# A change to a kernel

A Trainium2 kernel in Tile. Each change is traced through the code before it is run; then its result is given, and at the end why.

## The inputs

From the reference program:

~~~python
D_MODEL = 1024
BATCH = 1
SEQ = 256
DEPTH = 2
HEAD_DIM = 64
NSA_HEADS = 8
NSA_KV_HEADS = 2
NSA_GROUP = NSA_HEADS // NSA_KV_HEADS
RET_HEADS = 8
CMP_BLOCK = 32
CMP_STRIDE = 16
CMP_HIDDEN = 256
SEL_BLOCK = 64
N_SELECT = 16
N_LOCAL_SEL = 2
WINDOW = 512
Q_BLOCK = 128
RET_CHUNK = 128
D_FF = 3584
N_EXPERTS = 8
TOP_K = 2
PLE_DIM = 256
EPS = 1e-6
NEG_INF = -1e30
BIG = 1e9
N_DENSE = (DEPTH + 1) // 2
N_MOE = DEPTH // 2
NSA_Q_COLS = NSA_HEADS * HEAD_DIM
NSA_KV_COLS = NSA_KV_HEADS * HEAD_DIM
NSA_GATE_COLS = 3 * NSA_HEADS
RET_COLS = RET_HEADS * HEAD_DIM
SPLIT_SIZES = (NSA_Q_COLS,) + (NSA_KV_COLS,) * 6 + (NSA_GATE_COLS,) + (RET_COLS,) * 4
IN_COLS = NSA_Q_COLS + 6 * NSA_KV_COLS + NSA_GATE_COLS + 4 * RET_COLS
MIX_WIDTH = NSA_Q_COLS + RET_COLS
kernel_name = "hybrid_nsa_retention_moe_ple"
_drawn_inputs = setup_inputs
def setup_inputs(seed: int = 0) -> dict:
    key = jax.random.key(seed)
    k = jax.random.split(key, 21)
    nrm = lambda kk, shape, scale: jax.random.normal(kk, shape, jnp.float32) * scale
    gain = lambda kk, shape: 1.0 + 0.01 * jax.random.normal(kk, shape, jnp.float32)
    return {
        "x": nrm(k[0], (BATCH, SEQ, D_MODEL), 1.0),
        "p": nrm(k[1], (DEPTH, BATCH, SEQ, PLE_DIM), 1.0),
        "w_in": nrm(k[2], (DEPTH, D_MODEL, IN_COLS), D_MODEL ** -0.5),
        "w_out": nrm(k[3], (DEPTH, MIX_WIDTH, D_MODEL), MIX_WIDTH ** -0.5),
        "g_mix": gain(k[4], (DEPTH, D_MODEL)),
        "g_ffn": gain(k[5], (DEPTH, D_MODEL)),
        "g_ple": gain(k[6], (DEPTH, D_MODEL)),
        "g_final": gain(k[7], (D_MODEL,)),
        "cmp_pos": nrm(k[8], (DEPTH, 2, CMP_BLOCK, HEAD_DIM), 0.1),
        "cmp_w1": nrm(k[9], (DEPTH, 2, CMP_BLOCK, HEAD_DIM, CMP_HIDDEN), (CMP_BLOCK * HEAD_DIM) ** -0.5),
        "cmp_w2": nrm(k[10], (DEPTH, 2, CMP_HIDDEN, HEAD_DIM), CMP_HIDDEN ** -0.5),
        "ret_gn": gain(k[11], (DEPTH, RET_COLS)),
        "ffn_gate": nrm(k[12], (N_DENSE, D_MODEL, D_FF), D_MODEL ** -0.5),
        "ffn_up": nrm(k[13], (N_DENSE, D_MODEL, D_FF), D_MODEL ** -0.5),
        "ffn_down": nrm(k[14], (N_DENSE, D_FF, D_MODEL), D_FF ** -0.5),
        "moe_router": nrm(k[15], (N_MOE, D_MODEL, N_EXPERTS), D_MODEL ** -0.5),
        "moe_gate": nrm(k[16], (N_MOE, N_EXPERTS, D_MODEL, D_FF), D_MODEL ** -0.5),
        "moe_up": nrm(k[17], (N_MOE, N_EXPERTS, D_MODEL, D_FF), D_MODEL ** -0.5),
        "moe_down": nrm(k[18], (N_MOE, N_EXPERTS, D_FF, D_MODEL), D_FF ** -0.5),
        "ple_proj": nrm(k[19], (DEPTH, PLE_DIM, D_MODEL), PLE_DIM ** -0.5),
        "ple_gate": nrm(k[20], (DEPTH, D_MODEL, D_MODEL), D_MODEL ** -0.5),
    }
def setup_inputs(seed=0):
    import zlib
    import numpy as np
    out = dict(_drawn_inputs(seed))
    spreads = {}
    factors = {'g_ple': 200.0, 'g_final': 188.901, 'ret_gn': 10.033, 'g_ffn': 5.103, 'cmp_pos': 3.239}
    for name, (base, spread) in spreads.items():
        noise = np.random.default_rng([zlib.crc32(name.encode()), seed]).standard_normal(out[name].shape)
        drawn = base * np.exp(spread * noise) if base else spread * noise
        out[name] = __import__('jax').numpy.asarray(drawn.astype(out[name].dtype))
    for name, factor in factors.items():
        out[name] = (out[name] * factor).astype(out[name].dtype)
    return out
~~~

## The kernel

This version passes the check below. Parts that the changes do not touch are left out, as marked.

~~~python
from contextlib import ExitStack
import numpy as np
import concourse.bass as bass
import concourse.tile as tile
from concourse import mybir
from concourse._compat import with_exitstack
F32 = mybir.dt.float32
F32R = mybir.dt.float32r
I32 = mybir.dt.int32
AF = mybir.ActivationFunctionType
ALU = mybir.AluOpType
AX = mybir.AxisListType
S, D, FF, NE, PLE = 256, 1024, 3584, 8, 256
DEPTH = 2
KC = D // 128
NT = S // 128
FCH = FF // 512
CAP = 128
# ... lines 19 to 69 left out
    at, o = {}, 0
    for n in names:
        at[n] = (o, o + small[n].shape[1])
# ... lines 73 to 75 left out
def trunk(ctx: ExitStack, tc: tile.TileContext, a, cst, at, out, stop=None):
    nc = tc.nc
    ctx.enter_context(nc.allow_non_contiguous_dma(reason="strided parameter loads")) if hasattr(
        nc, "allow_non_contiguous_dma") else None
    base = ctx.enter_context(tc.tile_pool(name="base", bufs=1))
    rawp = ctx.enter_context(tc.tile_pool(name="rawp", bufs=RAWS))
    hip = ctx.enter_context(tc.tile_pool(name="hip", bufs=PARTS))
    lop = ctx.enter_context(tc.tile_pool(name="lop", bufs=PARTS))
    nrm = ctx.enter_context(tc.tile_pool(name="nrm", bufs=1))
    small = ctx.enter_context(tc.tile_pool(name="small", bufs=2))
    psw = ctx.enter_context(tc.tile_pool(name="psw", bufs=4, space=bass.MemoryType.PSUM))
    psa = ctx.enter_context(tc.tile_pool(name="psa", bufs=4, space=bass.MemoryType.PSUM))
    def bank(n=512):
        w = psw.tile([128, 512], F32, name="w")
        return w
    def acc():
        w = psa.tile([128, 512], F32, name="acc")
        return w
    h = base.tile([128, NT, D], F32, name="h")
    pack = base.tile([128, cst["pack"].shape[1]], F32, name="pack")
    K = {n: pack[:, o0:o1] for n, (o0, o1) in at.items()}
    ident = K["ident"]
# ... lines 98 to 108 left out
    def rest_in(N):
# ... lines 110 to 113 left out
        rows = nrm.tile([128, 128], F32, name="junk")
# ... lines 115 to 118 left out
    def transpose_rows(rows):
        pg = bank()
# ... lines 121 to 124 left out
    marks = {}
    def load(src, shape, pool=rawp, size=2048):
        n = shape[0] * shape[1]
        raw = pool.tile([128, size], F32, name="raw")
        v = raw[:, :n].rearrange("p (a b) -> p a b", b=shape[1])
        nc.sync.dma_start(v, src)
        return raw, v
# ... lines 132 to 137 left out
    def split(raw, shape, cuts=2, behind=(), pools=(hip, lop)):
        n = shape[0] * shape[1]
        m = raw.shape[1]
        hi = pools[0].tile([128, m], F32R, name="hi")
        lo = pools[1].tile([128, m], F32R, name="lo")
        for j in range(cuts):
            c = slice(j * n // cuts, (j + 1) * n // cuts)
            b = behind[j] if j < len(behind) else (None, None)
            order(nc.scalar.copy(hi[:, c], raw[:, c]), b[0])
            order(nc.vector.tensor_tensor(lo[:, c], raw[:, c], hi[:, c].bitcast(F32), op=ALU.subtract), b[1])
        return tuple(x[:, :n].rearrange("p (a b) -> p a b", b=shape[1]) for x in (hi, lo))
    def weights(src, shape, cuts=2, behind=()):
        raw, _ = load(src, shape)
        return split(raw, shape, cuts, behind)
    def part(w, kk, cols=slice(None)):
        return pair(w, slice(None), kk, cols)
    def mm3(o, l, r, start, stop, skip=False, behind=None):
        order(nc.tensor.matmul(o, l[0], r[0], start=start, stop=False, skip_group_check=skip), behind)
        nc.tensor.matmul(o, l[0], r[1], start=False, stop=False, skip_group_check=skip)
        nc.tensor.matmul(o, l[1], r[0], start=False, stop=stop, skip_group_check=skip)
    def pair(x, *ix):
        return x[0].__getitem__(ix), x[1].__getitem__(ix)
# ... lines 160 to 167 left out
        for _ in range(3):
# ... lines 169 to 172 left out
    class Norm:
        def __init__(self, src):
            self.src = src
            self.g = nrm.tile([128, D], F32, name="gb")
# ... lines 177 to 181 left out
        def half(self, t, n):
            if self.x is None:
                self.x = nrm.tile([128, NT, D], F32, name="xn")
            ns = slice(n * 512, (n + 1) * 512)
            marks["x"] = nc.vector.tensor_tensor(self.x[:, t, ns], h[:, t, ns], self.g[:, ns], op=ALU.mult)
            junk = nrm.tile([128, 512], F32, name="junk")
            nc.scalar.activation(junk, h[:, t, ns], AF.Square, scale=1.0 / 32.0, accum_out=self.ss[:, t, n:n + 1])
        def begin(self):
            self.hi = nrm.tile([128, KC, S], F32R, name="xhi")
            self.lo = nrm.tile([128, KC, S], F32R, name="xlo")
            return self.hi, self.lo
        def tile(self, t):
            q = slice(t * 128, (t + 1) * 128)
            for b in range(KC // 4):
                p = bank()
                for j in range(4):
                    k = 4 * b + j
                    nc.tensor.transpose(p[:, j * 128:(j + 1) * 128], self.x[:, t, k * 128:(k + 1) * 128], ident)
                pv = p.rearrange("p (k s) -> p k s", k=4)
                ks = slice(4 * b, 4 * b + 4)
                nc.scalar.copy(self.hi[:, ks, q], pv)
                nc.vector.tensor_tensor(self.lo[:, ks, q], pv, self.hi[:, ks, q].bitcast(F32), op=ALU.subtract)
        def factors(self, t, times=()):
            x, y, w, v = (small.tile([128, 1], F32, name="r1_" + c) for c in "xywv")
            it = small.tile([128, 1], I32, name="r1_i")
            ss = self.ss[:, t]
            nc.vector.scalar_tensor_tensor(x, ss[:, 0:1], EPS, ss[:, 1:2], op0=ALU.add, op1=ALU.add)
            nc.vector.tensor_scalar(it, x.bitcast(I32), 1, None, op0=ALU.arith_shift_right)
            nc.vector.tensor_scalar(y.bitcast(I32), it, -1.0, float(0x5f3759df), op0=ALU.mult, op1=ALU.add)
            nc.vector.scalar_tensor_tensor(w, y, y, x, op0=ALU.mult, op1=ALU.mult)
            nc.vector.scalar_tensor_tensor(y, w, -3.0, y, op0=ALU.add, op1=ALU.mult)
            nc.vector.scalar_tensor_tensor(w, y, y, x, op0=ALU.mult, op1=ALU.mult)
            nc.vector.scalar_tensor_tensor(v, w, -40.0 / 3.0, w, op0=ALU.add, op1=ALU.mult)
            nc.vector.scalar_tensor_tensor(y, v, 80.0, y, op0=ALU.add, op1=ALU.mult)
            r = small.tile([128, 1 + len(times)], F32, name=f"r{t}")
            for j, c in enumerate((1.0,) + tuple(times)):
                nc.vector.tensor_scalar(r[:, j:j + 1], y, c * -3.0 / 256.0, None, op0=ALU.mult)
            return [r[:, j:j + 1] for j in range(1 + len(times))]
    def along(rs):
# ... lines 221 to 225 left out
        R = nrm.tile([128, S], F32, name="R")
        nc.vector.tensor_copy(R, p[:, 0:S])
        return R
    def to_pair(pool, src, shape, name, bufs=None):
        hi = pool.tile(shape, F32R, name=name + "h", bufs=bufs)
        lo = pool.tile(shape, F32R, name=name + "l", bufs=bufs)
        nc.scalar.copy(hi, src)
        nc.vector.tensor_tensor(lo, src, hi.bitcast(F32), op=ALU.subtract)
        return hi, lo
    def accumulate(src, nk, lhs, finish, early=None):
        po = [[acc(), acc()] for t in range(NT)]
# ... lines 237 to 241 left out
        held = []
        for u in range(nu):
            w = weights(src(u), (2, 1024))
            held.append((u, w))
            if u < nu - 2 and not (early and u == 0):
                for t in range(NT):
                    if early and t:
                        early()
                        early = None
# ... lines 251 to 262 left out
    def residual(N, rs=None):
        def finish(t, n, p):
            hs = h[:, t, n * 512:(n + 1) * 512]
# ... lines 266 to 271 left out
    def mixer(i, pool, N, after, between, then):
# ... lines 273 to 303 left out
        R = along(rs)
        w = cols(512, 512)
        pk = [bank(), bank()]
        pk = [pk[c // 2][:, (c % 2) * 256:(c % 2 + 1) * 256] for c in (2, 3, 0, 1)]
# ... lines 308 to 310 left out
        for kv in range(2):
# ... lines 312 to 315 left out
            for g in range(2):
                for par in range(2):
                    sp = pk[2 + kv][g * 64:(g + 1) * 64, 0:1]
                    ap = bass.AP(tensor=sp.tensor, offset=sp.offset + par, ap=[sp.ap[0], [2, 16], [16, 15]])
                    dst = b[par * 64:(par + 1) * 64, :, g * 16:g * 16 + 15]
# ... lines 321 to 324 left out
        for br, src in ((2, pk[0]), (1, pk[1])):
# ... lines 326 to 341 left out
        for kv in range(2):
            pu = acc()
            wv = a["cmp_w1"][i, kv].rearrange("(j a) d n -> (a d) j n", a=2)
            for u in range(2):
                raw, v = load(wv[:, 8 * u:8 * u + 8, :], (8, 256))
# ... lines 347 to 368 left out
        gates = pool.tile([128, NT, 24], F32, name="gates")
# ... lines 370 to 372 left out
        nc.vector.tensor_scalar(gates, gates, 1.0, None, op0=ALU.add)
# ... lines 374 to 411 left out
        nc.scalar.activation(lcv, lcv, AF.Exp, scale=-1.0)
# ... lines 413 to 424 left out
        for t in range(NT):
            nk = 128 * (t + 1)
            po = acc()
            pov = po.rearrange("p (c q) -> p c q", c=4)
            for bi, br in enumerate((2, 1)):
                for g in range(2):
                    P = pool.tile([128, 4, nk], F32, name="P", bufs=3)
                    mn = small.tile([128, 4], F32, name="mn")
                    sm = small.tile([128, 4], F32, name="sm")
# ... lines 434 to 451 left out
                    for kc in range(t + 1):
                        pp = acc()
                        for c in range(4):
                            nc.tensor.transpose(pp[:, c * 128:(c + 1) * 128], P[:, c, kc * 128:(kc + 1) * 128], ident)
                        pT = pool.tile([128, 512], F32, name="pT", bufs=2)
                        if (g + kc) % 2:
                            nc.vector.tensor_copy(pT, pp)
                        else:
                            nc.scalar.copy(pT, pp)
                        nc.tensor.matmul(po[g * 64:(g + 1) * 64, :], vsw[:, kc, br - 1, g * 64:(g + 1) * 64], pT,
                                         start=(bi == 0 and kc == 0), stop=False, tile_position=(0, 64 * g),
                                         skip_group_check=True)
            if t == 0:
                ppt = acc()
                for t2 in range(NT):
                    nc.tensor.transpose(ppt[:, t2 * 128:(t2 + 1) * 128], lc[:, t2].rearrange("p c g n -> p (c g n)"), ident)
                pcT = pool.tile([128, NT, 128], F32, name="us0")
                nc.scalar.copy(pcT.rearrange("p t q -> p (t q)"), ppt[:, 0:256])
# ... lines 470 to 473 left out
            nc.scalar.copy(mn_[0], pov)
            nc.vector.tensor_tensor(mn_[1], pov, mn_[0].bitcast(F32), op=ALU.subtract)
            mns.append(mn_)
        wq = cols(1816, 512)
        wb = [bank(), bank()]
        proj_t(wq, [(wb[c // 2][:, (c % 2) * 256:(c % 2 + 1) * 256], slice(c * 128, (c + 1) * 128), c % 2 == 0)
                    for c in range(4)])
        qrT = pool.tile([128, 4, S], F32, name="qrT")
        for c2 in range(2):
            nc.scalar.copy(qrT[:, 2 * c2:2 * c2 + 2].rearrange("p c s -> p (c s)"), wb[c2])
        wk = cols(2328, 512)
        wb = [bank(), bank()]
        proj_t(wk, [(wb[c // 2][:, (c % 2) * 256:(c % 2 + 1) * 256], slice(c * 128, (c + 1) * 128), c % 2 == 0)
                    for c in range(4)])
        krT = nrm.tile([128, 4, S], F32, name="gb")
        for c2 in range(2):
            nc.scalar.copy(krT[:, 2 * c2:2 * c2 + 2].rearrange("p c s -> p (c s)"), wb[c2])
        wg_ = cols(2840, 512)
        wb = [bank(), bank()]
        jobs = [(wb[t], slice(0, 512), t, True) for t in range(2)]
        proj(wg_, jobs, (0,))
        proj(wg_, jobs, (1,), qk)
        sg = pool.tile([128, NT, 512], F32, name="qT")
        for t in range(NT):
            th = pool.tile([128, 512], F32, name="th")
            nc.scalar.activation(th, wb[t], AF.Tanh, scale=f[t][2])
            nc.vector.scalar_tensor_tensor(sg[:, t], th, 1.0, wb[t], op0=ALU.add, op1=ALU.mult)
        dec = nrm.tile([128, 2048], F32, name="xn")
# ... lines 502 to 504 left out
        for s in range(2):
            p = acc()
# ... lines 507 to 511 left out
        for c2 in range(2):
            for s in range(2):
                p = acc()
                pw = p.rearrange("p (c n) -> p c n", c=2)
                for j in range(2):
                    c = 2 * c2 + j
                    nc.tensor.matmul(pw[:, j], krT[s * 64:(s + 1) * 64, c, 0:128], qrT[s * 64:(s + 1) * 64, c, :],
                                     start=True, stop=True)
                dc = dv[:, s, 2 * c2:2 * c2 + 2]
# ... lines 521 to 523 left out
        for t in range(NT):
            p = acc()
            for hd in range(8):
                c, s = hd // 2, hd % 2
                e = slice(hd * 64, hd * 64 + 64)
# ... lines 529 to 533 left out
            nc.vector.tensor_reduce(mu, pw, axis=AX.X, op=ALU.add)
            nc.vector.tensor_scalar(mu, mu, 1.0 / 64, None, op0=ALU.mult)
            ce = cens[:, t]
            nc.vector.tensor_tensor(ce, pw, mu[:, :, None].to_broadcast([128, 8, 64]), op=ALU.subtract)
            sq = pool.tile([128, 8, 64], F32, name="th")
            nc.scalar.activation(sq, ce, AF.Square, scale=f[t][3])
            nc.vector.tensor_reduce(var[:, t], sq, axis=AX.X, op=ALU.add)
            cen.append(ce)
        mr_ = [pool.tile([128, 4, S], F32R, name=z) for z in ("vr", "xs")]
        wo = a["w_out"][i].rearrange("(k p) n -> p k n", p=128)
        prod = accumulate(lambda u: wo[:, 2 * u:2 * u + 2, :], KC,
                            lambda k, t: (pair(mns[t], slice(None), k) if k < 4 else
                                          pair(mr_, slice(None), k - 4, slice(t * 128, (t + 1) * 128))),
                            residual(after()))
        next(prod)
        next(prod)
        for t in range(NT):
# ... lines 551 to 555 left out
            nc.vector.tensor_tensor(cf, cf, sg[:, t], op=ALU.mult)
            p = bank()
            for c in range(4):
                nc.tensor.transpose(p[:, c * 128:(c + 1) * 128], cf[:, c * 128:(c + 1) * 128], ident)
            pw = p.rearrange("p (c q) -> p c q", c=4)
            q = slice(t * 128, (t + 1) * 128)
            for c in range(4):
                g = gT[:, 4 * i + c:4 * i + c + 1]
                nc.scalar.activation(mr_[0][:, c, q], pw[:, c], AF.Copy, scale=g)
                marks["mr"] = nc.vector.scalar_tensor_tensor(mr_[1][:, c, q], pw[:, c], g, mr_[0][:, c, q].bitcast(F32),
                                                              op0=ALU.mult, op1=ALU.subtract)
        for _ in prod:
            pass
    def dense(i, pool, keep, N, after):
# ... lines 570 to 573 left out
        wg = a["ffn_gate"][f].rearrange("(k p) n -> p k n", p=128)
        wu = a["ffn_up"][f].rearrange("(k p) n -> p k n", p=128)
        wd = a["ffn_down"][f].rearrange("(k p) n -> p k n", p=128)
        def up(m):
            pb = {}
            for nm, src in (("g", wg), ("u", wu)):
                pb[nm] = [bank(), bank()]
                for u in range(2):
                    w = weights(src[:, 4 * u:4 * u + 4, m * 512:(m + 1) * 512], (4, 512))
                    for c in range(4):
                        o = pb[nm][c // 2][:, (c % 2) * 256:(c % 2 + 1) * 256]
                        for kk in range(4):
                            mm3(o, part(w, kk, slice(c * 128, (c + 1) * 128)),
                                pair(x, slice(None), 4 * u + kk), start=(u == 0 and kk == 0 and c % 2 == 0),
                                stop=(u == 1 and kk == 3), skip=True)
                if not R:
                    scales()
            hs = []
            for c2 in range(2):
                sg = pool.tile([128, 512], F32, name="fs", bufs=2)
                nc.vector.tensor_tensor(sg.rearrange("p (c s) -> p c s", c=2), pb["g"][c2].rearrange("p (c s) -> p c s", c=2),
                                        R[0][:, None, :].to_broadcast([128, 2, S]), op=ALU.mult)
                nc.scalar.activation(sg, sg, AF.Silu)
                pr = pool.tile([128, 512], F32, name="fp", bufs=2)
                nc.vector.tensor_tensor(pr, sg, pb["u"][c2], op=ALU.mult)
                hs.append(to_pair(pool, pr, [128, 512], "fh", bufs=4))
            return hs
        H, rs, R = {}, [], []
        def scales():
            rs.extend(N.factors(t)[0] for t in range(NT))
            R.append(along(rs))
        def lhs(k, t):
            o = (k % 2) * 256 + t * 128
            return pair(H[k // 4][(k // 2) % 2], slice(None), slice(o, o + 128))
        down = accumulate(lambda u: wd[:, 2 * u:2 * u + 2, :], 4 * FCH, lhs, residual(after(), rs))
        for m in range(FCH):
            H[m] = up(m)
            if m:
                next(down)
                next(down)
        pp = ple_proj(i, pool, keep)
        for _ in down:
            pass
        return pp
    def ple_proj(i, pool, keep, name="pT", bufs=1):
        pin = nrm.tile([128, NT, PLE], F32, name="junk")
        nc.sync.dma_start(pin, a["p"][i, 0].rearrange("(t p) d -> p t d", p=128))
        pb = bank()
        for c in range(2):
            for t in range(NT):
                nc.tensor.transpose(pb[:, c * 256 + t * 128:c * 256 + (t + 1) * 128],
                                    pin[:, t, c * 128:(c + 1) * 128], ident)
        pT = to_pair(pool, pb, [128, 512], name, bufs)
        w = weights(a["ple_proj"][i].rearrange("(k p) n -> p k n", p=128), (2, 1024))
        pp = keep.tile([128, NT, D], F32, name="pp")
        for t in range(NT):
            for n in range(2):
                o = bank()
                for kk in range(2):
                    mm3(o, pair(pT, slice(None), slice(kk * 256 + t * 128, kk * 256 + (t + 1) * 128)),
                        part(w, kk, slice(n * 512, (n + 1) * 512)), start=(kk == 0), stop=(kk == 1))
                nc.scalar.activation(pp[:, t, n * 512:(n + 1) * 512], o, AF.Copy, scale=0.5)
        return pp
    def ple(i, pool, N, pp, after):
        x = N.begin()
        N.tile(0)
        nxt = after()
        rs = []
        def second():
            N.tile(1)
# ... lines 644 to 650 stand in the diff
            nc.vector.tensor_tensor(hs, hs, g, op=ALU.add)
            nxt.half(t, n)
        for _ in accumulate(lambda u: wg[:, 2 * u:2 * u + 2, :], KC,
                            lambda k, t: pair(x, slice(None), k, slice(t * 128, (t + 1) * 128)), finish, second):
            pass
    def moe(i, pool, N, N2, aside):
        f = i // 2
        xhi = nrm.tile([128, NT, D], F32R, name="xhi")
        xlo = nrm.tile([128, NT, D], F32R, name="xlo")
        rs = []
# ... lines 661 to 674 stand in the diff
            for b in range(KC // 4):
                p = bank()
# ... lines 677 to 683 stand in the diff
            marks["lT"] = nc.scalar.copy(lT[:, q], pl[0:NE, q])
            rs.append(N.factors(t)[0])
            plt.append(bank()[:, 0:NE])
# ... lines 687 to 695 stand in the diff
            nc.vector.tensor_tensor(c2, other, mine, op=ALU.is_equal)
            nc.vector.tensor_tensor(c2, c2, tie, op=ALU.mult)
            nc.vector.tensor_tensor(c1, c1, c2, op=ALU.add)
            nc.vector.tensor_reduce(rk, c1, axis=AX.X, op=ALU.add)
            marks["sel"] = nc.vector.tensor_scalar(sel[:, t], rk, 1.5, None, op0=ALU.is_lt)
            pp = bank()[:, 0:NE]
            nc.tensor.matmul(pp, tri[:, 0], sel[:, t], start=True, stop=(t == 0))
            if t:
                nc.tensor.matmul(pp, tri[:, 1], sel[:, 0], start=False, stop=True)
            nc.vector.scalar_tensor_tensor(pos[:, t], pp, 1.0, sel[:, t].bitcast(F32), op0=ALU.add, op1=ALU.mult)
            nc.vector.tensor_scalar(pos[:, t], pos[:, t], -1.0, None, op0=ALU.add)
        pc = bank()[:, 0:NE]
        for t in range(NT):
            nc.tensor.matmul(pc, tri[:, 1], sel[:, t], start=(t == 0), stop=(t == NT - 1))
        nc.vector.tensor_reduce(ovi, pc, axis=AX.X, op=ALU.max)
# ... lines 711 to 717 stand in the diff
            nc.vector.tensor_reduce(mx, lg, axis=AX.X, op=ALU.max)
            nc.vector.tensor_tensor(gate, lg, mx[:, :, None].to_broadcast([128, NT, NE]), op=ALU.subtract)
            nc.scalar.activation(gate, gate, AF.Exp)
            nc.vector.tensor_tensor(gate, gate, sel.bitcast(F32), op=ALU.mult)
            nc.vector.tensor_reduce(mx, gate, axis=AX.X, op=ALU.add)
            nc.vector.reciprocal(mx, mx)
            nc.vector.tensor_tensor(gate, gate, mx[:, :, None].to_broadcast([128, NT, NE]), op=ALU.mult)
            for t in range(NT):
# ... lines 726 to 909 stand in the diff
    def row(name, i):
        return a[name][i:i + 1, :]
    box = {"mix": Norm(row("g_mix", 0))}
    residual_in(box["mix"])
    rows = []
    nc.sync.dma_start(rt, a["moe_router"][0].rearrange("(k p) e -> p k e", p=128))
    def later(key, src):
        def make():
            box[key] = Norm(src).gains()
            return box[key]
        return make
    for i in range(DEPTH):
        with tc.tile_pool(name="mixp", bufs=1) as pool:
            N = box["mix"]
            mixer(i, pool, N, later("ffn", row("g_ffn", i)),
                  (lambda: rows.append(rest_in(N))) if i == 0 else lambda: None,
                  (lambda: transpose_rows(rows[0])) if i == 0 else lambda: None)
        if stop == f"mix{i}":
            return finish()
        with ExitStack() as ctx1:
            def open_pool(name):
                return ctx1.enter_context(tc.tile_pool(name=name, bufs=1))
            if i % 2 == 0:
                keep = open_pool("keep")
                with tc.tile_pool(name="ffnp", bufs=1) as pool:
                    pp = dense(i, pool, keep, box["ffn"], later("ple", row("g_ple", i)))
            else:
                pool = open_pool("moep")
                kept = []
                later("ple", row("g_ple", i))()
                moe(i, pool, box["ffn"], box["ple"], lambda xp: kept.append(ple_proj(i, xp, pool, "fh", 2)))
# ... lines 941 to 947 stand in the diff
    N = box["mix"]
    for t in range(NT):
        r = N.factors(t)[0]
        for n in range(2):
            y = N.x[:, t, n * 512:(n + 1) * 512]
            if n:
                nc.vector.tensor_scalar(y, y, r, None, op0=ALU.mult)
            else:
                nc.scalar.activation(y, y, AF.Copy, scale=r)
            nc.sync.dma_start(out[0, t * 128:(t + 1) * 128, n * 512:(n + 1) * 512], y)
def arrays_of(inputs):
    a = {n: np.ascontiguousarray(v) for n, v in inputs.items()}
    o = np.cumsum((0, 512) + (128,) * 6 + (24,) + (512,) * 4)
    q, kc, vc, ks, vs, kw, vw, gl, qr, kr, vr, gr = (a["w_in"][:, :, o[j]:o[j + 1]] for j in range(12))
    q = q.reshape(DEPTH, D, 2, 4, 64).transpose(0, 1, 3, 2, 4).reshape(DEPTH, D, 512)
    a["w_in"] = np.concatenate((vr, kw, ks, kc, vc, q, vs, vw, gl, qr, kr, gr), axis=2)
    w = a["w_out"].copy()
    w[:, :512] = a["w_out"][:, :512].reshape(DEPTH, 2, 4, 64, D).transpose(0, 2, 1, 3, 4).reshape(DEPTH, 512, D)
    a["w_out"] = w
    return a
def build(nc, a, stop=None):
    feed = {}
    def dram(name, v):
        feed[name] = v
        return nc.dram_tensor(name, v.shape, mybir.dt.from_np(v.dtype), kind="ExternalInput").ap()
    args = {n: dram("in_" + n, v) for n, v in a.items()}
    cs, at = shape_constants()
    cst = {n: dram("cst_" + n, v) for n, v in cs.items()}
    out = nc.dram_tensor("out_y", (1, S, D), F32, kind="ExternalOutput").ap()
    with tile.TileContext(nc) as tc:
        trunk(tc, args, cst, at, out, stop=stop)
    return feed
def kernel(**inputs):
    import concourse.bacc as bacc
    from concourse.bass_utils import run_bass_kernel_spmd
    nc = bacc.Bacc("TRN2", target_bir_lowering=False, num_devices=1)
    feed = build(nc, arrays_of(inputs))
    r = run_bass_kernel_spmd(nc, [feed], core_ids=[0])
    return r.results[0]["out_y"]
~~~

## The check

Each version is built for the chip and then run in the instruction-level simulator with its race detector on. The run must end, and the outputs must be finite and agree with the reference within bounds. A version can fail by a data race, a semaphore race, a deadlock, NaN or inf, wrong values, a read of memory that it has not written, or a refusal by the build. The simulator fills memory that was never written with NaN and refuses most reads of bytes that still belong to an earlier tile. Tile gives a tile its slot at its first write; tiles of one tag take their slots in the order in which the code first writes them, while other ready work may be reordered; a deadlock over slots is found when the kernel is built.

## Change 1, to the kernel above

~~~diff
--- before.py
+++ after.py
@@ -644,7 +644,7 @@
             rs.extend(N.factors(t, (0.5,)) for t in range(NT))
         wg = a["ple_gate"][i].rearrange("(k p) n -> p k n", p=128)
         def finish(t, n, p):
-            g = pool.tile([128, 512], F32, name="pg", bufs=2)
+            g = pool.tile([128, 512], F32, name="fs", bufs=2)
             nc.scalar.activation(g, p, AF.Tanh, scale=rs[t][1])
             nc.vector.scalar_tensor_tensor(g, g, 1.0, pp[:, t, n * 512:(n + 1) * 512], op0=ALU.add, op1=ALU.mult)
             hs = h[:, t, n * 512:(n + 1) * 512]
@@ -661,14 +661,13 @@
         gates = pool.tile([128, NT, NE, 2], F32, name="gate")
         pos = pool.tile([128, NT, NE], F32, name="pos")
         ovi = pool.tile([128, 1], I32, name="ovi")
-        rtr = ExitStack()
-        rp = rtr.enter_context(tc.tile_pool(name="rtr", bufs=1))
         pl = acc()
         sel = pool.tile([128, NT, NE], F32R, name="sel")
         lg = pool.tile([128, NT, NE], F32, name="lg")
-        lT = rp.tile([NE, S], F32, name="lT")
+        lT = nrm.tile([NE, S], F32, name="R")
         tie = K["tie"].rearrange("p (e f) -> p e f", f=NE)
         plt = []
+        cmp = pool.tile([128, NT, 3, NE, NE], F32, name="pp")
         for t in range(NT):
             q = slice(t * 128, (t + 1) * 128)
             xt = []
@@ -677,7 +676,7 @@
                 for j in range(4):
                     k = 4 * b + j
                     nc.tensor.transpose(p[:, j * 128:(j + 1) * 128], N.x[:, t, k * 128:(k + 1) * 128], ident)
-                xt.append(rp.tile([128, 4, 128], F32, name="xft", bufs=4))
+                xt.append(pool.tile([128, 4, 128], F32, name=("fs", "fhh")[t], bufs=2))
                 marks["xt"] = nc.scalar.copy(xt[b].rearrange("p j s -> p (j s)"), p)
             for k in range(KC):
                 nc.tensor.matmul(pl[0:NE, q], rt[:, k, :], xt[k // 4][:, k % 4], start=(k == 0), stop=(k == KC - 1))
@@ -687,9 +686,7 @@
             nc.tensor.transpose(plt[t], lT[:, q], ident[0:NE, 0:NE])
         for t in range(NT):
             nc.vector.tensor_scalar(lg[:, t], plt[t], rs[t], None, op0=ALU.mult)
-            c1 = rp.tile([128, NE, NE], F32, name="c1", bufs=2)
-            c2 = rp.tile([128, NE, NE], F32, name="c2", bufs=2)
-            rk = rp.tile([128, NE], F32, name="rk", bufs=2)
+            c1, c2, rk = cmp[:, t, 0], cmp[:, t, 1], cmp[:, t, 2, 0]
             mine = lg[:, t, :, None].to_broadcast([128, NE, NE])
             other = lg[:, t, None, :].to_broadcast([128, NE, NE])
             nc.vector.tensor_tensor(c1, other, mine, op=ALU.is_gt)
@@ -711,7 +708,6 @@
         for t in range(NT):
             nc.scalar.copy(xhi[:, t], N.x[:, t])
             nc.vector.tensor_tensor(xlo[:, t], N.x[:, t], xhi[:, t].bitcast(F32), op=ALU.subtract)
-        rtr.close()
         def weigh():
             gate = gates[:, :, :, 0]
             mx = pool.tile([128, NT], F32, name="mx")
@@ -726,184 +722,196 @@
                 nc.vector.tensor_copy(gates[:, t, :, 1], rs[t].to_broadcast([128, NE]))
         wg, wu = (a[n][f].rearrange("e (k p) n -> e p k n", p=128) for n in ("moe_gate", "moe_up"))
         wd = a["moe_down"][f].rearrange("e (k p) n -> e p k n", p=128)
-        def experts(shift, xp, nb):
-            def select(e2):
-                sm = xp.tile([128, NT, 2, 128], F32R, name="selm")
+        xp = pool
+        def select(e2):
+            sm = xp.tile([128, NT, 2, 128], F32R, name="selm")
+            for t in range(NT):
+                for j in range(2):
+                    nc.vector.tensor_scalar(sm[:, t, j], K["slots"], pos[:, t, 2 * e2 + j:2 * e2 + j + 1], None, op0=ALU.is_equal)
+            xg = [[xp.tile([128, KC, 128], F32R, name="xg" + z, bufs=3) for z in "hl"] for j in range(2)]
+            return [sm, None, None, xg]
+        def factors(e2, G):
+            sm = G[0]
+            G[2] = gs = xp.tile([128, 2, 3], F32, name="gs", bufs=2)
+            p = bank()
+            for j in range(2):
                 for t in range(NT):
-                    for j in range(2):
-                        e = 2 * e2 + j
-                        if shift:
-                            nc.vector.tensor_scalar(sm[:, t, j], K["slots"], float(shift), pos[:, t, e:e + 1],
-                                                    op0=ALU.add, op1=ALU.is_equal)
-                        else:
-                            marks["selm"] = nc.vector.tensor_scalar(sm[:, t, j], K["slots"], pos[:, t, e:e + 1], None, op0=ALU.is_equal)
-                xg = [[xp.tile([128, KC, 128], F32R, name="xg" + z, bufs=3) for z in "hl"] if not shift else None for j in range(2)]
-                return [sm, None, None, xg]
-            def factors(e2, G):
-                sm = G[0]
-                G[2] = gs = xp.tile([128, 2, 3], F32, name="gs", bufs=nb)
+                    nc.tensor.matmul(p[:, 2 * j:2 * j + 2], sm[:, t, j].bitcast(F32), gates[:, t, 2 * e2 + j],
+                                     start=(t == 0), stop=(t == NT - 1))
+            nc.vector.tensor_copy(gs[:, :, 0:2], p[:, 0:4].rearrange("p (j c) -> p j c", j=2))
+            nc.vector.tensor_tensor(gs[:, :, 2], gs[:, :, 0], gs[:, :, 1], op=ALU.mult)
+        def back(G):
+            sm = G[0]
+            G[1] = sT = xp.tile([128, 2, S], F32R, name="selt")
+            p = bank()
+            for j in range(2):
+                for t in range(NT):
+                    nc.tensor.transpose(p[:, j * 256 + t * 128:j * 256 + (t + 1) * 128], sm[:, t, j].bitcast(F32), ident)
+            nc.scalar.copy(sT.rearrange("p j s -> p (j s)"), p)
+        def gather(G, k2, both=False):
+            sm, _, _, xg = G
+            for v, src in enumerate((xhi, xlo)):
                 p = bank()
+                for kk in range(2):
+                    k = 2 * k2 + kk
+                    for t in range(NT):
+                        nc.tensor.matmul(p[:, kk * 256:(kk + 1) * 256], src[:, t, k * 128:(k + 1) * 128],
+                                         sm[:, t].rearrange("p j s -> p (j s)"), start=(t == 0), stop=(t == NT - 1))
+                pk = p.rearrange("p (k j s) -> p k j s", k=2, j=2)
                 for j in range(2):
-                    for t in range(NT):
-                        nc.tensor.matmul(p[:, 2 * j:2 * j + 2], sm[:, t, j].bitcast(F32), gates[:, t, 2 * e2 + j],
-                                         start=(t == 0), stop=(t == NT - 1))
-                nc.vector.tensor_copy(gs[:, :, 0:2], p[:, 0:4].rearrange("p (j c) -> p j c", j=2))
-                nc.vector.tensor_tensor(gs[:, :, 2], gs[:, :, 0], gs[:, :, 1], op=ALU.mult)
-            def back(G):
-                sm = G[0]
-                G[1] = sT = xp.tile([128, 2, S], F32R, name="selt")
+                    dst = xg[j][v][:, 2 * k2:2 * k2 + 2]
+                    if both and v:
+                        nc.vector.tensor_copy(dst, pk[:, :, j])
+                    else:
+                        nc.scalar.copy(dst, pk[:, :, j])
+        early = [((None, marks["mr"]),) * 2, ((marks["xt"], marks["x"]), (marks["lT"], marks["sel"])),
+                 ((marks["lT"], marks["sel"]),) * 2]
+        cuts = [1]
+        def stretches(src, rows, n):
+            a = 2048 // n
+            for u in range(rows // a):
+                w = weights(src[:, a * u:a * u + a, :], (a, n), *((2, early.pop(0)) if early else (cuts[0],)))
+                for kk in range(a):
+                    yield a * u + kk, part(w, kk)
+        def column(src, e, m, xg):
+            o = bank()
+            for k, w in stretches(src[e, :, :, m * 512:(m + 1) * 512], KC, 512):
+                mm3(o, pair(xg[e % 2], slice(None), k), w, start=(k == 0), stop=(k == KC - 1))
+            return o
+        def turn(sg):
+            p = bank()
+            for c in range(4):
+                nc.tensor.transpose(p[:, c * 128:(c + 1) * 128], sg[:, c * 128:(c + 1) * 128], ident)
+            return to_pair(xp, p, [128, 512], "fh", bufs=2)
+        def down(e, m, hT, pd):
+            for c, w in stretches(wd[e, :, 4 * m:4 * m + 4, :], 4, D):
+                for n in range(2):
+                    mm3(pd[n], pair(hT, slice(None), slice(c * 128, (c + 1) * 128)),
+                        pair(w, slice(None), slice(n * 512, (n + 1) * 512)),
+                        start=(m == 0 and c == 0), stop=(m == FCH - 1 and c == 3))
+        def leave(p, g, y):
+            nc.scalar.activation(y[0], p, AF.Copy, scale=g)
+            nc.vector.scalar_tensor_tensor(y[1], p, g, y[0].bitcast(F32), op0=ALU.mult, op1=ALU.subtract)
+        def scatter(st, y, hs):
+            p = bank()[:, 0:hs.shape[-1]]
+            nc.tensor.matmul(p, st, y[0], start=True, stop=False)
+            nc.tensor.matmul(p, st, y[1], start=False, stop=True)
+            nc.vector.tensor_tensor(hs, p, hs, op=ALU.add)
+        def tiles(e, y, sT, after=None):
+            for t in range(NT):
+                for n in range(2):
+                    scatter(sT[:, e % 2, t * 128:(t + 1) * 128], y[n], h[:, t, n * 512:(n + 1) * 512])
+                    if after is not None:
+                        after(t, n)
+        def spill():
+            sm = xp.tile([128, NT, 2, 128], F32R, name="selm")
+            st = nrm.tile([128, S], F32R, name="R")
+            gs = xp.tile([128, 2, 3], F32, name="gs", bufs=2)
+            xg = nrm.tile([128, 2, KC, 128], F32R, name="xn")
+            wt = xp.tile([128, 4, 512], F32R, name="pp")
+            sg = xp.tile([128, 512], F32, name="fs", bufs=2)
+            fh = [xp.tile([128, 512], F32R, name="fh" + z, bufs=2) for z in "hl"]
+            raw, w, y = wt[:, 0].bitcast(F32), (wt[:, 1], wt[:, 2]), (wt[:, 3, 0:256], wt[:, 3, 256:512])
+            def fetch(src):
+                nc.sync.dma_start(raw, src)
+                nc.scalar.copy(w[0], raw)
+                nc.vector.tensor_tensor(w[1], raw, w[0].bitcast(F32), op=ALU.subtract)
+            for e in range(NE):
+                for t in range(NT):
+                    nc.vector.tensor_scalar(sm[:, t, 0], K["slots"], float(CAP), pos[:, t, e:e + 1],
+                                            op0=ALU.add, op1=ALU.is_equal)
                 p = bank()
-                for j in range(2):
-                    for t in range(NT):
-                        nc.tensor.transpose(p[:, j * 256 + t * 128:j * 256 + (t + 1) * 128], sm[:, t, j].bitcast(F32), ident)
-                nc.scalar.copy(sT.rearrange("p j s -> p (j s)"), p)
-            def gather(G, k2, both=False):
-                sm, _, _, xg = G
+                for t in range(NT):
+                    nc.tensor.transpose(p[:, t * 128:(t + 1) * 128], sm[:, t, 0].bitcast(F32), ident)
+                nc.scalar.copy(st, p[:, 0:S])
+                p = bank()
+                for t in range(NT):
+                    nc.tensor.matmul(p[:, 0:2], sm[:, t, 0].bitcast(F32), gates[:, t, e], start=(t == 0), stop=(t == NT - 1))
+                nc.vector.tensor_copy(gs[:, 0, 0:2], p[:, 0:2])
+                nc.vector.tensor_tensor(gs[:, 0, 2:3], gs[:, 0, 0:1], gs[:, 0, 1:2], op=ALU.mult)
                 for v, src in enumerate((xhi, xlo)):
-                    p = bank()
-                    for kk in range(2):
-                        k = 2 * k2 + kk
+                    for k in range(KC):
+                        p = bank()
                         for t in range(NT):
-                            nc.tensor.matmul(p[:, kk * 256:(kk + 1) * 256], src[:, t, k * 128:(k + 1) * 128],
-                                             sm[:, t].rearrange("p j s -> p (j s)"), start=(t == 0), stop=(t == NT - 1))
-                    pk = p.rearrange("p (k j s) -> p k j s", k=2, j=2)
-                    for j in range(2):
-                        if xg[j] is None:
-                            continue
-                        dst = xg[j][v][:, 2 * k2:2 * k2 + 2]
-                        if both and v:
-                            nc.vector.tensor_copy(dst, pk[:, :, j])
-                        else:
-                            nc.scalar.copy(dst, pk[:, :, j])
-            early = [] if shift else [((None, marks["mr"]),) * 2, ((marks["xt"], marks["x"]), (marks["lT"], marks["sel"])),
-                                      ((marks["lT"], marks["sel"]),) * 2]
-            def stretches(src, rows, n):
-                if shift:
-                    a = 1024 // n
-                    for u in range(rows // a):
-                        raw, _ = load(src[:, a * u:a * u + a, :], (a, n), xp, 1024)
-                        w = split(raw, (a, n), 1, (), (xp, xp))
-                        for kk in range(a):
-                            yield a * u + kk, part(w, kk)
-                    return
-                a = 2048 // n
-                for u in range(rows // a):
-                    w = weights(src[:, a * u:a * u + a, :], (a, n), *((2, early.pop(0)) if early else (cuts[0],)))
-                    for kk in range(a):
-                        yield a * u + kk, part(w, kk)
-            def column(src, e, m, xg):
-                o = bank()
-                for k, w in stretches(src[e, :, :, m * 512:(m + 1) * 512], KC, 512):
-                    mm3(o, pair(xg[e % 2], slice(None), k), w, start=(k == 0), stop=(k == KC - 1))
-                return o
-            def turn(sg):
-                p = bank()
-                for c in range(4):
-                    nc.tensor.transpose(p[:, c * 128:(c + 1) * 128], sg[:, c * 128:(c + 1) * 128], ident)
-                return to_pair(xp, p, [128, 512], "fh", bufs=nb)
-            cuts = [1]
-            def down(e, m, hT, pd):
-                for c, w in stretches(wd[e, :, 4 * m:4 * m + 4, :], 4, D):
-                    for n in range(2):
-                        mm3(pd[n], pair(hT, slice(None), slice(c * 128, (c + 1) * 128)), pair(w, slice(None), slice(n * 512, (n + 1) * 512)),
-                            start=(m == 0 and c == 0), stop=(m == FCH - 1 and c == 3))
-            def leave(e, n, pd, gs, y):
-                g = gs[:, e % 2, 2:3]
-                nc.scalar.activation(y[0], pd[n], AF.Copy, scale=g)
-                nc.vector.scalar_tensor_tensor(y[1], pd[n], g, y[0].bitcast(F32), op0=ALU.mult, op1=ALU.subtract)
-            def scatter(e, t, n, y, sT):
-                p = bank()
-                st = sT[:, e % 2, t * 128:(t + 1) * 128]
-                nc.tensor.matmul(p, st, y[0], start=True, stop=False)
-                nc.tensor.matmul(p, st, y[1], start=False, stop=True)
-                hs = h[:, t, n * 512:(n + 1) * 512]
-                nc.vector.tensor_tensor(hs, p, hs, op=ALU.add)
-            prev = left = None
-            def routed(e2, j=None):
-                G = select(e2)
-                if shift:
-                    G[3][j] = [xp.tile([128, KC, 128], F32R, name="xg" + z) for z in "hl"]
-                for k2 in range(KC // 2):
-                    gather(G, k2, True)
-                if shift:
-                    factors(e2, G)
-                    back(G)
-                else:
-                    weigh()
-                return G
-            def drain():
-                e, m, sg, pd, g = prev
-                cuts[0] = 2
-                down(e, m, turn(sg), pd)
-                if shift:
-                    for n in range(2):
-                        y = xp.tile([128, 2, 512], F32R, name="y")
-                        y = y[:, 0], y[:, 1]
-                        leave(e, n, pd, g[2], y)
-                        for t in range(NT):
-                            scatter(e, t, n, y, g[1])
-                    return
-                y = [xp.tile([128, 2, 512], F32R, name="xg" + z, bufs=3) for z in "hl"]
-                y = [(v[:, 0], v[:, 1]) for v in y]
-                for n in range(2):
-                    leave(e, n, pd, g[2], y[n])
-                for t in range(NT):
-                    for n in range(2):
-                        scatter(e, t, n, y[n], g[1])
-                        N2.half(t, n)
-            G = nxt = routed(0, 0)
-            for e in range(NE):
-                if shift and e:
-                    drain()
-                    prev = None
-                    G = routed(e // 2, e % 2)
-                G = nxt if e % 2 == 0 and not shift else G
+                            nc.tensor.matmul(p[:, 0:128], src[:, t, k * 128:(k + 1) * 128], sm[:, t, 0],
+                                             start=(t == 0), stop=(t == NT - 1))
+                        nc.scalar.copy(xg[:, v, k], p[:, 0:128])
                 pd = [acc(), acc()]
                 for m in range(FCH):
-                    og = column(wg, e, m, G[3])
-                    if G[2] is None:
-                        factors(0, G)
-                    if prev is not None:
-                        prev = prev[:2] + (turn(prev[2]),) + prev[3:]
-                    if left is not None:
-                        pe, y, sT = left
-                        left = None
-                        for t in range(NT):
-                            for n in range(2):
-                                scatter(pe, t, n, y[n], sT)
-                    ou = column(wu, e, m, G[3])
-                    sg = xp.tile([128, 512], F32, name="fs", bufs=nb)
-                    nc.scalar.activation(sg, og, AF.Silu, scale=G[2][:, e % 2, 1:2])
-                    nc.vector.tensor_tensor(sg, sg, ou, op=ALU.mult)
-                    if not shift:
-                        if m == 2 and e % 2 == 0:
-                            back(G)
-                        if e % 2 and e + 1 < NE:
-                            if m == 1:
-                                nxt = select(e // 2 + 1)
-                                factors(e // 2 + 1, nxt)
-                            elif 2 <= m < 6:
-                                gather(nxt, m - 2)
-                        if e == NE - 1 and m == 2:
-                            aside(xp)
-                    if prev is not None:
-                        pe, pm, hT, ppd, g = prev
-                        down(pe, pm, hT, ppd)
-                        if pm == FCH - 1:
-                            y = nrm.tile([128, 2, 2, 512], F32R, name="xn")
-                            y = [(y[:, n, 0], y[:, n, 1]) for n in range(2)]
-                            for n in range(2):
-                                leave(pe, n, ppd, g[2], y[n])
-                            left = (pe, y, g[1])
-                    prev = (e, m, sg, pd, G)
-            drain()
-        flag = nc.values_load(ovi[0:1, 0:1], min_val=0, max_val=S)
-        with tc.tile_pool(name="ovf", bufs=1) as xp:
-            with tc.If(flag > CAP):
-                weigh()
-                experts(CAP, xp, 1)
-        with tc.tile_pool(name="exp", bufs=1) as xp:
-            experts(0, xp, 2)
+                    po = []
+                    for src in (wg, wu):
+                        po.append(bank())
+                        for k in range(KC):
+                            fetch(src[e, :, k, m * 512:(m + 1) * 512])
+                            mm3(po[-1], (xg[:, 0, k], xg[:, 1, k]), w, start=(k == 0), stop=(k == KC - 1))
+                    nc.scalar.activation(sg, po[0], AF.Silu, scale=gs[:, 0, 1:2])
+                    nc.vector.tensor_tensor(sg, sg, po[1], op=ALU.mult)
+                    p = bank()
+                    for c in range(4):
+                        nc.tensor.transpose(p[:, c * 128:(c + 1) * 128], sg[:, c * 128:(c + 1) * 128], ident)
+                    nc.scalar.copy(fh[0], p)
+                    nc.vector.tensor_tensor(fh[1], p, fh[0].bitcast(F32), op=ALU.subtract)
+                    for c in range(4):
+                        for n in range(2):
+                            fetch(wd[e, :, 4 * m + c, n * 512:(n + 1) * 512])
+                            mm3(pd[n], pair(fh, slice(None), slice(c * 128, (c + 1) * 128)), w,
+                                start=(m == 0 and c == 0), stop=(m == FCH - 1 and c == 3))
+                for b in range(4):
+                    leave(pd[b // 2][:, (b % 2) * 256:(b % 2 + 1) * 256], gs[:, 0, 2:3], y)
+                    for t in range(NT):
+                        scatter(st[:, t * 128:(t + 1) * 128], y, h[:, t, b * 256:(b + 1) * 256])
+        prev = left = None
+        G = nxt = select(0)
+        for k2 in range(KC // 2):
+            gather(G, k2, True)
+        weigh()
+        for e in range(NE):
+            if e == 3:
+                flag = nc.values_load(ovi[0:1, 0:1], min_val=0, max_val=S)
+                with tc.If(flag > CAP):
+                    spill()
+            G = nxt if e % 2 == 0 else G
+            pd = [acc(), acc()]
+            for m in range(FCH):
+                og = column(wg, e, m, G[3])
+                if G[2] is None:
+                    factors(0, G)
+                if prev is not None:
+                    pe, pm, psg, ppd, g = prev
+                    hT = turn(psg)
+                if left is not None:
+                    tiles(*left)
+                    left = None
+                ou = column(wu, e, m, G[3])
+                sg = xp.tile([128, 512], F32, name="fs", bufs=2)
+                nc.scalar.activation(sg, og, AF.Silu, scale=G[2][:, e % 2, 1:2])
+                nc.vector.tensor_tensor(sg, sg, ou, op=ALU.mult)
+                if m == 2 and e % 2 == 0:
+                    back(G)
+                if e % 2 and e + 1 < NE:
+                    if m == 1:
+                        nxt = select(e // 2 + 1)
+                        factors(e // 2 + 1, nxt)
+                    elif 2 <= m < 6:
+                        gather(nxt, m - 2)
+                if e == NE - 1 and m == 2:
+                    aside(xp)
+                if prev is not None:
+                    down(pe, pm, hT, ppd)
+                    if pm == FCH - 1:
+                        y = nrm.tile([128, 2, 2, 512], F32R, name="xn")
+                        y = [(y[:, n, 0], y[:, n, 1]) for n in range(2)]
+                        for n in range(2):
+                            leave(ppd[n], g[2][:, pe % 2, 2:3], y[n])
+                        left = (pe, y, g[1])
+                prev = (e, m, sg, pd, G)
+        cuts[0] = 2
+        down(e, m, turn(sg), pd)
+        y = [xp.tile([128, 2, 512], F32R, name="xg" + z, bufs=3) for z in "hl"]
+        y = [(v[:, 0], v[:, 1]) for v in y]
+        for n in range(2):
+            leave(pd[n], G[2][:, e % 2, 2:3], y[n])
+        tiles(e, y, G[1], N2.half)
     def finish():
         for t in range(NT):
             nc.sync.dma_start(out[0, t * 128:(t + 1) * 128, :], h[:, t])
@@ -941,7 +949,7 @@
                 pp = kept[0]
             if stop == f"ffn{i}":
                 return finish()
-            ple(i, open_pool("plep"), box["ple"], pp,
+            ple(i, pool if i % 2 else open_pool("plep"), box["ple"], pp,
                 later("mix", row("g_mix", i + 1) if i + 1 < DEPTH else a["g_final"]))
         if stop == f"ple{i}":
             return finish()
~~~

### Trace

1. The diff in order.
 - `ple.finish`: tag "pg" becomes "fs", bufs=2, [128,512] F32.
 - Router head: pool "rtr" goes. `lT` [8,256] moves to nrm tag "R", and `cmp` [128,2,3,8,8] takes moep tag "pp".
 - `xt` moves to tags "fs" (t=0) and "fhh" (t=1), bufs=2.
 - `c1, c2, rk` become slices of `cmp`, and `rtr.close()` goes.
 - Experts: pools "ovf" and "exp" go, and the tags of "exp" move into moep. The overflow pass becomes `spill()`, using selm, R, gs, xn, pp, fs, fhh and fhl, run under `tc.If` at `e == 3`. The loop is flattened, and the drain is inlined.
 - Call site: `ple` gets moep when i=1.

2. "fs" in `ple`. For i=0 the pool is a fresh plep, and two 2 KiB slots hold `g`. For i=1 `pool` is still moep, opened on `ctx1`. The last earlier "fs" tile is `sg` of e=7, m=6, read by `turn(sg)` before `tiles(...)`. It is therefore released ahead of `ple`.

3. Router `xt`. KC//4 = 2, so t=0 makes two "fs" tiles and t=1 two "fhh" tiles, which is four live at most, as before. [128,4,128] and [128,512] are both 2 KiB. `to_pair(..., "fh", bufs=2)` forms "fhh" and "fhl", the same tag and bufs. The readers are the router matmuls, ahead of any expert `sg` or `turn`. Mixing F32 and F32R in a tag is harmless because a slot is sized in bytes.

4. `lT` in "R". The earlier holder is mixer R, whose readers come before moe. `lT[:, q]` is written by `nc.scalar.copy` for each t before that t's transpose reads it over 8 partitions. The next holder is `st` in spill, far later.

5. `cmp` in "pp". c1 and c2 are [128,8,8]; `cmp[:, t, 2, 0]` is [128,8], fitting the reduce output `rk`. Each slice is written before it is read: c1 by is_gt, c2 by is_equal, rk by the reduce. The holders run cmp, then `wt` (2048 floats), then pp from `aside` at e=7, m=2. Each is dead before the next first write, so bufs=1 suffices.

6. Space. exp lay inside moep at the peak before, with pp also in moep, since `aside` passes `pool` as keep. The same tags now sit in one pool; rtr and plep on i=1 disappear, and R and xn already exist at equal or larger size. There is no growth.

7. Does spill at e=3 meet live tiles? `prev` is (2,6,sg,pd,G1), with its `turn` and `down` pending.
 - "fs": sg holds one slot and spill's `sg` takes the other.
 - "selm": sm of G1 was last read by `back(G)` at e=2, m=2, so it is free. `select(2)` comes at e=3, m=1.
 - "gs": gs0 was last read by `leave` for e=1 at e=2, m=0. gs1 is live, so spill takes the other slot, and gs2 at e=3, m=1 follows the If.
 - "xn": y of e=1 was scattered at e=2, m=1. y of e=2 is first written at e=3, m=0, after the If.
 - "fhh"/"fhl": every hT was consumed within its own m.
 No tag needs a slot whose release lies after the block.

8. PSUM accumulators. psa has 4 slots; pd of e=2 holds two. Spill makes two per expert, eight times. Would a strict rotation reach the held two at spill's second expert and stall? The mixer closes this: at t=1 `po = acc()` stays open while eight `pp = acc()` tiles pass through the same four slots. A free slot is therefore given, not the oldest. Spill's pd is read by `leave` before the next pair is written. e=3's `pd` is first written after the If, in the two slots it returned. psw holds nothing across the boundary, because og and ou of (2,6) were consumed by `sg`; inside spill at most two `po` and one `p` overlap.

9. Spill operands. `sm[:, t, 0]` is written for both t, and index 1 is neither written nor read. `gs[:, 0, 0:2]` and `2:3` are written before the Silu and leave scales, and row 1 is never read. All 16 [128,128] blocks of `xg` are copied from PSUM. The DMA writes `wt[:, 0].bitcast(F32)` with an F32 source, so no cast falls on the sync queue; w[0] and w[1] are rounded by ScalarE and VectorE writes into F32R. GpSimd does not touch PSUM. The Trainium skill states one matmul output must fit one bank of 512 fp32: the outputs are at most 512 columns, and `mm3` chains start once per bank.

10. Spill values. `slots + 128 == pos` selects ranks 128 to 255. `xg[:, v, k]` is [d, slot], and 8 k steps with hi and lo feed po. sg = silu(rs·og)·ou; `leave` scales by gate·rs. `st` is [slot, token], so `scatter` yields [token, 256], added into the b-th quarter of h. The four b values cover 1024 columns.

11. Overwriting `raw`. Each `fetch` rewrites wt[:,0..2] that prior matmuls or copies read. These are ordinary tile accesses, for which Tile generates the waits; `y` in wt[:,3] is disjoint.

12. Flattened loop. First trip e=0, m=0: `G[2] is None`, so `factors(0, G)` fills gs before Silu. `weigh()` wrote gates earlier, so the single call serves both spill and factors. Middle trip e=2, m=0: hT is turned, `down(1, 6)` stops pd, y goes to xn, and `left` is (1, y, sT0). At m=1 `tiles(*left)` reads sT0; at m=2 `back(G1)` rewrites selt afterwards. Last: `down(7, 6)`, y in "xgh" and "xgl" of 4 KiB each, scattered with sT3, and N2.half after each block. xn is free, since y of e=6 was scattered at e=7, m=1.

13. xg with 3 slots: G0 takes two. G1 at e=1, m=2 needs two: the spare slot and the one e=0 released. e=1's stays. Spill does not touch xgh or xgl, so the sequence is unaltered.

14. `early` edges. The three entries are popped by the first three `weights` calls at e=0, m=0. Every mark (mr, xt, x, lT, sel) belongs to an instruction written earlier that needs none of these splits. `marks["selm"]` has no printed reader. The body of `order` is left out.

15. Moved `values_load`. `ovi` keeps its own tag until e=3, written by the reduce over `pc`. Tiles live across the If (sg, pd, gs1, xg, selt) keep their slots whichever way it branches.

16. Weighing: no step reached a fault. The riskiest new access is spill inside a block amid live tiles, chiefly its accumulators; the mixer's long-lived `po = acc()` among many `pp = acc()` closes it, with last-reader timings for selm, gs and xn. The remaining doubt is builder handling of the If with outer-pool tiles. The forecast is that it passes.

Verdict before the run: it passes the check (chance of passing: 82 in 100).

### Result

The version deadlocked.

~~~text
DeadlockException: Deadlock detected!
Tile gb_22837 (needed by I-22839, InstDMACopy from kernel.py::180) is waiting for a slot of tag 'gb' (without tag= or offset=, a tile's tag is its name) of pool 'nrm' (bufs=1); all of that tag's slots are held by gb_5636.
Tile acc_8599 (needed by I-8515, BassTileConditionalBlock from kernel.py::871) is waiting for a slot of tag 'acc' (without tag= or offset=, a tile's tag is its name) of pool 'psa' (bufs=4); only 2 of that tag's slots are held (by acc_7617, acc_7618), but this control-flow block can't start until as many are free as its body uses.
Tile hi_18209 (needed by I-18211, InstTensorCopy from kernel.py::146) is waiting for a slot of tag 'hi' (without tag= or offset=, a tile's tag is its name) of pool 'hip' (bufs=3); all of that tag's slots are held by hi_18145, hi_18163, hi_18191.
Tile raw_18406 (needed by I-18407, InstDMACopy from kernel.py::130) is waiting for a slot of tag 'raw' (without tag= or offset=, a tile's tag is its name) of pool 'rawp' (bufs=8); all of that tag's slots are held by raw_18207, raw_18228, raw_18246, raw_18270, raw_18288, raw_18332, raw_18350, raw_18388.
If the tiles on a line above must be live at the same time, raise bufs= for their tag or give some of them another tag.
  line 992, in kernel: feed = build(nc, arrays_of(inputs))
  line 985, in build: with tile.TileContext(nc) as tc:
~~~

## Trying a fix

The `acc` line names the conditional block I-8515 and `acc_8599`. Only 2 of the 4 `psa` slots are held, by `acc_7617` and `acc_7618`, the `pd` of e=2, whose `down` and `leave` come after the block. The block must find free, before it starts, all that its body uses. Step 8 counts only two live at once, but `pd = [acc(), acc()]` inside spill's expert loop creates sixteen tiles, so the body likely claims more than the two free slots. Placing `spill()` at `e == 3` set this off. The `raw`, `hi` and `gb` lines show later work queued behind it. The repair can limit the body to two `acc` tiles. One pair before the loop does so; `leave` reads each expert's sums before the next `start`. The body's `fs` and `gs` need one slot beside one held.

~~~diff
--- before.py
+++ after.py
@@ -813,4 +813,5 @@
             fh = [xp.tile([128, 512], F32R, name="fh" + z, bufs=2) for z in "hl"]
             raw, w, y = wt[:, 0].bitcast(F32), (wt[:, 1], wt[:, 2]), (wt[:, 3, 0:256], wt[:, 3, 256:512])
+            pd = [acc(), acc()]
             def fetch(src):
                 nc.sync.dma_start(raw, src)
@@ -837,5 +838,4 @@
                                              start=(t == 0), stop=(t == NT - 1))
                         nc.scalar.copy(xg[:, v, k], p[:, 0:128])
-                pd = [acc(), acc()]
                 for m in range(FCH):
                     po = []
~~~

Two held accumulators plus two in the body make exactly the four slots of `psa`, however the block counts reuse. Each expert restarts both banks with `start` at m=0, c=0, after the previous `leave` has read them, and Tile orders that reuse. The body's many `bank()` tiles may claim all four `psw` slots, but `og` and `ou` of e=2 are already consumed by then. A hidden fault elsewhere in the block remains the main risk, and it weighs less than the exact slot match. Chance of passing: 83 in 100.

The patched version was refused by the build.

~~~text
DOES NOT COMPILE: [INTERNAL_ERROR] [NCC_INLA001] Unhandled exception with message: === BIR verification failed ===
Reason: Instruction output is consumed by FP32r matmult I-8605 but is not rounded to FP32r
Instruction: I-8602
Opcode: DMACopy
Instruction Source: (DMACopy: I-8602)Source Kernel "kernel:"File "kernel.py",line 817
Output index: 0
Argument AP:
Access Pattern: [[2048,128],[1,512]]
Offset: 0
Memory Location: {pp_8520}@SB<0,179104>(128x8192)#Internal DebugInfo: <pp_8520||[128, 4, 512]>
[cut]
~~~

### A second try, on top of the first

The run passes the slot scheduling and shows no deadlock, so the first fault is gone and another that it hid now shows. I-8602 is a DMA whose output starts at offset 0 of `pp_8520`, with step 2048 and 512 elements: `wt[:, 0].bitcast(F32)`, written by `fetch`. The matmul I-8605 follows three instructions later, and `mm3` gives it `w[0]` in `wt[:, 1]` of the same tile. The bytes are disjoint, but the refusal is likely judged by memory location, so step 9's separate views do not help. The change packed `raw` into the F32R tile. The repair must land raw weights in their own F32 tile. `nrm` tag "junk" already has 2 KiB for `pin`; the ffn norm's halves precede the block, and `pin` returns at e=7. `xg`, `sm`, `st`, `fh` and `y` receive only compute-engine writes. The message is cut.

~~~diff
--- before.py
+++ after.py
@@ -812,5 +812,6 @@
             sg = xp.tile([128, 512], F32, name="fs", bufs=2)
             fh = [xp.tile([128, 512], F32R, name="fh" + z, bufs=2) for z in "hl"]
-            raw, w, y = wt[:, 0].bitcast(F32), (wt[:, 1], wt[:, 2]), (wt[:, 3, 0:256], wt[:, 3, 256:512])
+            raw = nrm.tile([128, 512], F32, name="junk")
+            w, y = (wt[:, 1], wt[:, 2]), (wt[:, 3, 0:256], wt[:, 3, 256:512])
             pd = [acc(), acc()]
             def fetch(src):
~~~

No DMA writes a tile read by an F32R matmul in the block any more: ScalarE and VectorE round into `wt[:, 1:4]`, and `raw` is plain F32. Tag "junk" keeps its 2 KiB size and has no live holder at `e == 3`, so neither space nor slots should grow. `wt[:, 0]` is now neither written nor read. The remaining risk is a refusal or race that this build error hid, since the simulator has not yet run. Chance of passing: 84 in 100.

The patched version passed the check.

The run confirms that the block gets its slots with one `pd` pair and that `raw` in its own F32 tile clears the refusal; nothing was run on a chip. The patch cures both faults for the check. It gives up a second accumulator pair across spill's experts and leaves `wt[:, 0]` unused, so `wt` could shrink to three rows. That "the ffn norm's halves precede the block" rests partly on left-out lines. The `raw` hunk ran only together with the hoist. It changes no value that a matmul reads, for the operand rows were already rounded; it only moves the raw weights to a tile of their own, which the build accepts.

## Why change 1 failed

The first message gives the deciding rule: a control-flow block cannot start until as many slots of a tag are free as its body uses. The two held slots cannot be freed first. `turn` takes "fhh" and "fhl", and `leave` for e=2 writes a tile of "xn"; in those tags spill's `fh` and `xg` come earlier in the code.

Before the change, the overflow `experts(CAP, xp, 1)` also made `pd` per expert inside an If. It ran before the main experts, when no `pd` was open and `pl` had been read.

The second message gives another rule: an output that an FP32r matmul consumes must be rounded to FP32r. The matmul read only rounded rows, so the verifier likely asks this of every writer of the tile. Before the change `load` put the raw weights in an F32 tile of their own, and `split` rounded them into separate tiles.

On a chip. The build stops while the instructions are being ordered, so no program exists and nothing reaches a chip.

The trace in hindsight. Step 8 went wrong. It asked the right question, then closed it with "A free slot is therefore given, not the oldest", taken from the mixer's `po = acc()` among `pp = acc()`. Those lines are straight-line code. Spill stands in `tc.If(flag > CAP)`, which is scheduled as one discrete unit, so its slots have to be free before it starts. Counting the body's 2 × 8 = 16 acc tiles against four slots, two of them open, shows the conflict in printed lines.

Step 7's "No tag needs a slot whose release lies after the block" is false for acc. The step left acc out of its list, though it had itself noted that `down` of `prev` was pending. Step 16 repeated the mixer argument, yet its closing doubt about "builder handling of the If with outer-pool tiles" pointed at the first fault.

Step 9 looked at the line of the second fault. It checked the DMA for a cast and found `w[0]` and `w[1]` rounded, but did not ask whether an unrounded DMA write may share an F32R tile with matmul operands. The patched version separates them.

To carry over. When a conditional block moves to a point where tiles of an outer pool are still open, count for each tag the tiles its whole body creates, capped at the slots, against those free there, and check whether the held ones are released only by instructions that must follow the block. Also keep raw DMA data out of any tile that an F32R matmul reads, even where the views are disjoint.
